# A change to a kernel

A Trainium2 kernel in raw Bass. Each change is traced through the code before it is run; then its result is given, and at the end why.

## The inputs

From the reference program:

~~~python
D_MODEL = 1024
BATCH = 1
SEQ = 512
DEPTH = 2
DEC_BATCH = 8
DEC_SEQ = 1
PAST_LEN = 2048
PAGE_SIZE = 128
HEAD_DIM = 64
N_HEADS_A = D_MODEL // 256
N_HEADS_B = D_MODEL // 256
N_HEADS_C = D_MODEL // 256
DK_B = 128
DV_B = 128
DIL_PATTERNS = ((128, 1), (512, 4), (2048, 16))
WIN_MAX = 2048
ROPE_THETA = 10000.0
CONV_K = 4
DELTA_CHUNK = 64
SB_BLOCK = 128
SB_QK_SCALE = 0.3
PEER_HEADS = 8
PEER_KEYS = 128
PEER_TOPK = 16
PEER_KEY_DIM = 128
PEER_EXPERTS = PEER_KEYS * PEER_KEYS
PEER_BLOCK = 128
RMS_EPS = 1e-6
A_W = N_HEADS_A * HEAD_DIM
B_QK = N_HEADS_B * DK_B
B_V = N_HEADS_B * DV_B
C_W = N_HEADS_C * HEAD_DIM
CONV_CH = 2 * B_QK + B_V
IN_SPLITS = (A_W, A_W, A_W, B_QK, B_QK, B_V, B_V, N_HEADS_B, N_HEADS_B, C_W, C_W, C_W)
N_IN = 3 * A_W + 2 * B_QK + 2 * B_V + 2 * N_HEADS_B + 3 * C_W
kernel_name = 'hybrid_dilated_delta_stickbreak_peer_step'
~~~

The reference program's inputs, by name, type and shape:

~~~text
x_prompt: float32 [1, 512, 1024]
x_sample: float32 [8, 1, 1024]
cache_win_k: float32 [2, 8, 2048, 4, 64]
cache_win_v: float32 [2, 8, 2048, 4, 64]
cache_sb_k: float32 [2, 160, 128, 4, 64]
cache_sb_v: float32 [2, 160, 128, 4, 64]
state_conv: float32 [2, 8, 3, 1536]
state_delta: float32 [2, 8, 4, 128, 128]
page_table: int32 [8, 16]
c_prompt: float32 [1, 1024]
c_sample: float32 [8, 1024]
w_ada: float32 [2, 1024, 6144]
b_ada: float32 [2, 6144]
norm1_g: float32 [2, 1024]
norm2_g: float32 [2, 1024]
w_in: float32 [2, 1024, 3592]
b_q_c: float32 [2, 256]
b_k_c: float32 [2, 256]
qnorm_a: float32 [2, 64]
knorm_a: float32 [2, 64]
conv_w: float32 [2, 4, 1536]
a_log: float32 [2, 4]
dt_bias: float32 [2, 4]
gnorm_b: float32 [2, 128]
w_out: float32 [2, 1024, 1024]
peer_wq: float32 [2, 1024, 1024]
peer_keys: float32 [2, 8, 2, 128, 64]
peer_u: float32 [2, 16384, 1024]
peer_v: float32 [2, 16384, 1024]
~~~

## The kernel

This version passes the check below. Parts that the changes do not touch are left out, as marked.

~~~python
from contextlib import ExitStack
import numpy as np
import concourse.bass as bass
from concourse import mybir
P = 128
D = 1024
KD = D // P
SEQ = 512
NT = SEQ // P
TILES = NT + 1
NB = 8
DEPTH = 2
HD = 64
# ... lines 14 to 16 left out
CONV_CH = 3 * NH * DK
CC = CONV_CH // P
KW = 4
# ... lines 20 to 22 left out
PH = 8
PK = 128
TOPK = 16
EXPERTS = PK * PK
SLOTS = PH * TOPK
# ... lines 28 to 31 left out
GBLK = 512
F32 = mybir.dt.float32
I32 = mybir.dt.int32
U32 = mybir.dt.uint32
ALU = mybir.AluOpType
ACT = mybir.ActivationFunctionType
AX = mybir.AxisListType.X
# ... lines 39 to 49 left out
def constants():
    c = np.zeros((P, CONST_W), np.float32)
    def put(name, a):
        lo, _ = CONST_AT[name]
# ... lines 54 to 74 left out
    half = HD // 2
# ... lines 76 to 106 left out
        self.sbuf, self.cols, self.at = sbuf, cols, 0
# ... lines 108 to 118 left out
def bc(ap, axis, n):
    u = ap.unsqueeze(axis)
    return u.broadcast_to([n if i == axis else s for i, s in enumerate(u.shape)])
def build(nc, ins, outs):
    x_prompt, x_sample = ins["x_prompt"], ins["x_sample"]
    with ExitStack() as ctx:
        def sem(name):
            return ctx.enter_context(nc.semaphore(name))
        arena_cols = 52800
        AR = Arena(ctx.enter_context(nc.sbuf_tensor("arena", [P, arena_cols], F32)), arena_cols)
        ps = [ctx.enter_context(nc.psum_tensor(f"bank{i}", [P, GBLK], F32)) for i in range(8)]
# ... lines 130 to 135 left out
        dve_own = sem("dve_own")
        act_own = sem("act_own")
        pool_own = sem("pool_own")
        pe2dve = sem("pe2dve")
        pe2act = sem("pe2act")
        dve2pe = sem("dve2pe")
        act2pe = sem("act2pe")
        dve2act = sem("dve2act")
        act2dve = sem("act2dve")
        act_free = sem("act_free")
        dve_free = sem("dve_free")
        dve2sp = sem("dve2sp")
        act2sp = sem("act2sp")
        dve2pool = sem("dve2pool")
        pool2dve = sem("pool2dve")
        pool2pe = sem("pool2pe")
        ring_free = sem("ring_free")
        GR = 8
        HALF = GR // 2
        gathered = [sem(f"gathered{i}") for i in range(GR)]
# ... lines 156 to 159 left out
        X = AR.room(TILES, D)
        CN = AR.room(CONST_W)
        MOD9 = AR.room(MOD)
        O = AR.room(TILES, D)
        CT = AR.room(KD, NB + 1)
        LB = AR.room(8)
        def cst(name, rows=P):
            lo, hi = CONST_AT[name]
            return CN[0:rows, lo:hi]
        ident = cst("ident")
        vec, act_, pe_ = nc.vector, nc.scalar, nc.tensor
# ... lines 171 to 174 left out
            def _(sp):
                sp.dma_start(CN, ins["consts"]).then_inc(loaded, 16)
                sp.dma_start(C9[0:NB, :], ins["c_sample"]).then_inc(loaded, 16)
                sp.dma_start(C9[NB:NB + 1, :], ins["c_prompt"]).then_inc(loaded, 16)
                sp.dma_start(X[:, 0:NT, :], x_prompt[0].rearrange("(t p) d -> p t d", p=P)).then_inc(loaded2, 16)
                sp.dma_start(X[0:NB, NT, :], x_sample.rearrange("b s d -> (b s) d")).then_inc(loaded2, 16)
                sp.wait_ge(loaded2, 32).then_inc(loaded2, -32)
            @block.vector
            def _(dve):
                vec.memset(LB, 0.0)
            @block.scalar
            def _(act):
                act.wait_ge(loaded, 48).then_inc(loaded, -48)
                act_.activation(C9[0:NB + 1, :], C9[0:NB + 1, :], ACT.Silu).then_inc(act2pe, 1)
                act.wait_ge(pe2act, 1).then_inc(pe2act, -1)
                act_.copy(CT, ps[0][:, 0:KD * (NB + 1)].rearrange("p (k n) -> p k n", k=KD))
            @block.tensor
            def _(pe):
                pe.wait_ge(act2pe, 1).then_inc(act2pe, -1)
                for k in range(KD):
                    last = pe_.transpose(ps[0][:, k * 9:k * 9 + 9], C9[0:9, k * P:(k + 1) * P], ident[0:9, 0:9])
                last.then_inc(pe2act, 1)
        AR.at = base_mark
        def modulation(l):
            mark = AR.at
            W = [AR.room(KD, GBLK) for _ in range(3)]
# ... lines 201 to 204 left out
            with nc.Block() as block:
# ... lines 206 to 227 left out
                def _(dve):
# ... lines 229 to 236 left out
                    for i, s in enumerate((1, 4)):
                        seg = MOD9[0:R9, s * D:(s + 1) * D]
                        vec.scalar_tensor_tensor(seg, seg, 1.0, NG[:, i, :], ALU.add, ALU.mult)
            AR.at = mark
        def norm(shift, HT):
# ... lines 242 to 244 left out
            SS = AR.room(TILES)
# ... lines 246 to 297 left out
        def project(l, HT, PA, PC, PZ, BA, BT, DB):
            mark = AR.at
            W = [AR.room(KD, GBLK) for _ in range(2)]
# ... lines 301 to 329 left out
                def _(sp):
                    for n, (lo, hi, _) in enumerate(chunks):
                        if n >= 2:
                            sp.wait_ge(freed[n - 2], 1).then_inc(freed[n - 2], -1)
                        sp.dma_start(W[n % 2][:, :, 0:hi - lo], wi[:, :, lo:hi]).then_inc(w_landed[n % 2], 16)
                    sp.wait_ge(freed[-2], 1).then_inc(freed[-2], -1)
                    sp.wait_ge(freed[-1], 1).then_inc(freed[-1], -1)
# ... lines 337 to 376 left out
                def _(pool):
                    nc.gpsimd.memset(BT[:, :, 0:3], 0.0)
            AR.at = mark
        def heads_of_a_and_c(l, PA, PC):
# ... lines 381 to 384 left out
            SS = AR.room(TILES, 8)
# ... lines 386 to 393 left out
                def _(act):
                    act.wait_ge(dve2act, 1).then_inc(dve2act, -1)
                    rsqrt(SS, SS, 1.0 / HD).then_inc(act2dve, 1)
# ... lines 397 to 440 left out
        def transpose_heads(PA, PC, QT):
            with nc.Block() as block:
                @block.tensor
                def _(pe):
                    for i in range(8):
                        src, lo = (PA, PC)[i // 4], (i % 4) * P
                        for t in range(NT):
                            last = pe_.transpose(ps[i][:, t * P:(t + 1) * P], src[:, t, lo:lo + P], ident)
                        last.then_inc(pe2act if i % 4 < 2 else pe2dve, 1)
                @block.scalar
                def _(act):
                    for i in (0, 1, 4, 5):
                        act.wait_ge(pe2act, 1).then_inc(pe2act, -1)
                        act_.mul(QT[:, i, :], ps[i][:, :], HD ** -0.5)
                @block.vector
                def _(dve):
                    for i in (2, 3, 6, 7):
                        dve.wait_ge(pe2dve, 1).then_inc(pe2dve, -1)
                        vec.tensor_copy(QT[:, i, :], ps[i][:, :])
# ... lines 460 to 462 left out
        def attend_a(QT, PA):
# ... lines 464 to 470 left out
            with nc.Block() as block:
                def scores(n):
                    i, h = items[n]
                    w = (i + 1) * P
                    pe_.matmul(ps[n % 2][:, 0:w], head_rows(QT, 0, h)[:, i * P:(i + 1) * P],
                               head_rows(QT, 2, h)[:, 0:w], start=True, stop=True).then_inc(pe2dve, 1)
# ... lines 477 to 521 left out
        def attend_c(QT, PC):
            mark = AR.at
            SP = [[AR.room(SEQ) for _ in range(NT)] for _ in range(2)]
            W = [[AR.room(SEQ) for _ in range(NT)] for _ in range(2)]
            E1 = [AR.room(SEQ) for _ in range(2)]
            items = [(h, ks) for h in range(NH) for ks in reversed(range(NT))]
            with nc.Block() as block:
                def scores(n, bank, start, stop):
                    h, ks = items[n]
                    return pe_.matmul(bank[:, 0:SEQ - ks * P], head_rows(QT, 6, h)[:, ks * P:(ks + 1) * P],
                                      head_rows(QT, 4, h)[:, ks * P:SEQ], start=start, stop=stop)
# ... lines 533 to 593 left out
        def convolve(l, BT):
            mark = AR.at
            CWR = AR.room(P, rows=KW * CC)
            CW = AR.room(KW, CC)
# ... lines 598 to 601 left out
            with nc.Block() as block:
                @block.sync
                def _(sp):
                    sp.dma_start(CWR, ins["conv_w"][l].rearrange("j (c p) -> (j c) p", p=P)).then_inc(loaded, 16)
                    sp.wait_ge(act2sp, 1).then_inc(act2sp, -1)
                    sp.dma_start(outs["conv_prompt"][l, 0].rearrange("j (c p) -> (j c) p", p=P), LAST).then_inc(stored, 16)
                    sp.wait_ge(stored, 16).then_inc(stored, -16)
# ... lines 609 to 630 left out
                def _(dve):
# ... lines 632 to 634 left out
                    for c in range(CC):
# ... lines 636 to 640 left out
                        for j in range(1, KW):
                            i_ = vec.scalar_tensor_tensor(t, BT[:, c, j:j + SEQ], CW[:, j, c:c + 1], t, ALU.mult, ALU.add)
# ... lines 643 to 665 left out
                def _(sp):
                    sp.dma_start(AL, ins["a_log"][l].partition_broadcast(P)).then_inc(loaded, 16)
                    sp.dma_start(DT, ins["dt_bias"][l].partition_broadcast(P)).then_inc(loaded, 16)
# ... lines 669 to 680 left out
                def _(dve):
                    dve.wait_ge(loaded, 32).then_inc(loaded, -32)
                    vec.tensor_tensor(A, BA[:, :, NH:2 * NH], bc(DT, 1, TILES), ALU.add).then_inc(dve2act, 1)
                    dve.wait_ge(act2dve, 1).then_inc(act2dve, -1)
                    vec.scalar_tensor_tensor(E, A, 0.0, E, ALU.max, ALU.add).then_inc(dve_own, 1)
                    vec.wait_ge(dve_own, 1).then_inc(dve_own, -1)
                    vec.scalar_tensor_tensor(G[:, 1], E, -1.0, bc(AL, 1, TILES), ALU.mult, ALU.mult)
# ... lines 688 to 777 left out
                def _(pool):
                    for n, (v, t) in enumerate(rounds):
                        if n >= 2:
                            pool.wait_ge(dve2pool, 1).then_inc(dve2pool, -1)
                        m = cst("levels")[:, v * P:(v + 1) * P]
                        nc.gpsimd.tensor_tensor(H4(LM[n % 2]), H4(L[:, t, :]), bc(m, 1, NH), ALU.mult).then_inc(pool2pe, 1)
                    pool.wait_ge(dve2pool, 2).then_inc(dve2pool, -2)
# ... lines 785 to 805 left out
                def _(act):
                    for n in range(len(rounds)):
                        act.wait_ge(pe2act, 1).then_inc(pe2act, -1)
                        act_.copy(YB[n % 2], ps[n % 2][:, :]).then_inc(act2pe, 1)
                @block.vector
                def _(dve):
                    for n, (v, t) in enumerate(rounds):
                        dve.wait_ge(pe2dve, 1).then_inc(pe2dve, -1)
                        dve.sem_inc(dve2pool, 1)
                        vec.tensor_tensor(R[:, t, :], R[:, t, :], ps[2 + n % 2][:, :], ALU.subtract)
                        vec.tensor_tensor(T[:, t, :], T[:, t, :], ps[4 + n % 2][:, :], ALU.subtract).then_inc(dve2pe, 1)
# ... lines 817 to 863 left out
                def _(sp):
                    sp.wait_ge(dve2sp, 1).then_inc(dve2sp, -1)
                    sp.dma_start(outs["delta_prompt"][l, 0].rearrange("h k v -> k h v"), H4(S)).then_inc(stored, 16)
                    sp.wait_ge(stored, 16).then_inc(stored, -16)
            AR.at = mark
        def gated_norm(l, PZ):
# ... lines 870 to 872 left out
            SS = AR.room(TILES * NH)
# ... lines 874 to 877 left out
                def _(sp):
                    sp.dma_start(GN, ins["gnorm_b"][l].partition_broadcast(P)).then_inc(loaded, 16)
                @block.scalar
                def _(act):
                    act_.activation(PZ, PZ, ACT.Silu).then_inc(act2dve, 1)
                    act.wait_ge(dve2act, 1).then_inc(dve2act, -1)
                    rsqrt(SS, SS, 1.0 / DK).then_inc(act2dve, 1)
# ... lines 885 to 901 left out
        def delta_sample(l, DB, G):
            mark = AR.at
            NP_ = NB * NH
            SC = AR.room(KW - 1, CONV_CH, rows=NB)
            CB = AR.room(KW, CONV_CH, rows=NB)
            ACC = AR.room(CONV_CH, rows=NB)
            TM = AR.room(CONV_CH, rows=NB)
            SS = AR.room(8, rows=NB)
# ... lines 910 to 922 left out
            with nc.Block() as block:
# ... lines 924 to 964 left out
                def _(dve):
# ... lines 966 to 968 left out
                    for j in range(KW - 1):
                        vec.tensor_tensor(TM, SC[:, j, :], CB[:, j, :], ALU.mult).then_inc(dve_own, 1)
                        vec.wait_ge(dve_own, 1).then_inc(dve_own, -1)
                        i_ = vec.tensor_tensor(ACC, ACC, TM, ALU.add)
# ... lines 973 to 1025 left out
        def attend_sample(l, mixer, SRC):
# ... lines 1027 to 1033 left out
            W = AR.room(NB * ns * NH)
# ... lines 1035 to 1055 left out
            with nc.Block() as block:
                @block.gpsimd
                def _(pool):
                    if mixer == "a":
                        for kb in KB:
                            nc.gpsimd.memset(kb[:, 3, 0:AW], 0.0)
                            last = nc.gpsimd.memset(kb[:, :, AW:AW + 1], 1.0)
                        last.then_inc(pool2dve, 1)
# ... lines 1064 to 1123 left out
                def _(dve):
                    for b in range(NB):
# ... lines 1126 to 1131 left out
                        vec.tensor_reduce(zb, kb.rearrange("p s (h e) -> p s h e", h=NH), AX, ALU.add).then_inc(dve_own, 1)
                        vec.wait_ge(dve_own, 1).then_inc(dve_own, -1)
                        dve.sem_inc(ring_free, 1)
                    if mixer == "a":
                        z3 = Z.rearrange("p (b m) -> p b m", b=NB)
                        vec.tensor_tensor(z3, z3, bc(cst("own_mask"), 1, NB), ALU.add).then_inc(dve2pe, 1)
                        dve.wait_ge(pe2dve, 1).then_inc(pe2dve, -1)
                        vec.tensor_reduce(MX[:, 0:1], ps[4][:, 0:P], AX, ALU.max).then_inc(dve2pe, 1)
                        dve.wait_ge(pe2dve, 1).then_inc(pe2dve, -1)
                        vec.tensor_reduce(MB.rearrange("p (b h) -> p b h", b=NB), ps[5][0:1, 0:P].rearrange("p (b s h) -> p b h s", b=NB, s=ns),
                                          AX, ALU.max).then_inc(dve2pe, 1)
                        dve.wait_ge(pe2dve, 1).then_inc(pe2dve, -1)
                        mb = ps[6][:, 0:NB * NH].rearrange("p (b h) -> p b h", b=NB)
                        vec.tensor_tensor(z4(W), z4(Z), bc(mb, 2, ns), ALU.subtract).then_inc(dve2act, 1)
                    else:
                        vec.engine_nop().then_inc(dve2act, 1)
                        dve.wait_ge(act2dve, 1).then_inc(act2dve, -1)
                        vec.scalar_tensor_tensor(W, Z, 0.0, W, ALU.max, ALU.add).then_inc(dve_own, 1)
                        vec.wait_ge(dve_own, 1).then_inc(dve_own, -1)
                        src = W
                        step, k = 1, 0
                        while step < ns:
# ... lines 1154 to 1157 left out
                            step, k, src = 2 * step, k + 1, dst
# ... lines 1159 to 1162 left out
                        last.then_inc(dve2pe, 1)
                    for b in range(NB):
                        dve.wait_ge(pe2dve, 1).then_inc(pe2dve, -1)
                        dve.sem_inc(ring_free, 1)
                        if mixer == "a":
                            vec.reciprocal(MX[0:NH, b:b + 1], ps[b % 2][0:NH, AW:AW + 1]).then_inc(dve_own, 1)
                            vec.wait_ge(dve_own, 1).then_inc(dve_own, -1)
                            vec.scalar_tensor_tensor(OD[b % 2], ps[b % 2][0:NH, 0:AW], MX[0:NH, b:b + 1], cst("head_diag", NH),
                                                     ALU.mult, ALU.mult).then_inc(dve2pe, 1)
                        else:
                            vec.tensor_tensor(OD[b % 2], ps[b % 2][0:NH, 0:AW], cst("head_diag", NH), ALU.mult).then_inc(dve2pe, 1)
            AR.at = mark
        def out_projection(l):
            mark = AR.at
            W = AR.room(KD, D)
            OT = AR.room(KD, SEQ + NB)
            GP = AR.room(D)
            TM = [AR.room(GBLK) for _ in range(2)]
            with nc.Block() as block:
                @block.sync
                def _(sp):
                    sp.dma_start(W, ins["w_out"][l].rearrange("(k p) n -> p k n", p=P)).then_inc(w_landed[0], 16)
                @block.tensor
                def _(pe):
# ... lines 1187 to 1190 left out
                    for g in range(2 * TILES):
                        t, half = g // 2, g % 2
# ... lines 1193 to 1201 left out
                    for g in range(2 * TILES):
                        t, half = g // 2, g % 2
                        rows = P if t < NT else NB
                        if g >= 2:
                            pe.wait_ge(dve_free, 1).then_inc(dve_free, -1)
                        for k in range(KD):
                            last = pe_.matmul(ps[2 + g % 2][0:rows, :], OT[:, k, t * P:t * P + rows], W[:, k, half * GBLK:(half + 1) * GBLK],
                                              start=(k == 0), stop=(k == KD - 1))
                        last.then_inc(pe2dve, 1)
                    pe.wait_ge(dve_free, 2).then_inc(dve_free, -2)
                @block.scalar
                def _(act):
                    act.wait_ge(pe2act, 1).then_inc(pe2act, -1)
                    act_.copy(GP[:, 0:GBLK], ps[6][:, :])
                    act_.copy(GP[:, GBLK:D], ps[7][:, :]).then_inc(act2dve, 1)
                    for g in range(2 * TILES):
                        t, half = g // 2, g % 2
                        rows = P if t < NT else NB
                        act.wait_ge(pe2act, 1).then_inc(pe2act, -1)
                        act_.copy(OT[:, half * 4:half * 4 + 4, t * P:t * P + rows],
                                  ps[g % 2][:, :].rearrange("p (j n) -> p j n", j=4)[:, :, 0:rows]).then_inc(act_free, 1)
                @block.vector
                def _(dve):
                    dve.wait_ge(act2dve, 1).then_inc(act2dve, -1)
                    for g in range(2 * TILES):
                        t, half = g // 2, g % 2
                        rows = P if t < NT else NB
                        c = slice(half * GBLK, (half + 1) * GBLK)
                        gate = GP[:, c] if t < NT else MOD9[0:NB, 2 * D + half * GBLK:2 * D + (half + 1) * GBLK]
                        dve.wait_ge(pe2dve, 1).then_inc(pe2dve, -1)
                        vec.tensor_tensor(TM[g % 2][0:rows, :], ps[2 + g % 2][0:rows, :], gate, ALU.mult).then_inc(dve_own, 1)
                        vec.wait_ge(dve_own, 1).then_inc(dve_own, -1)
                        dve.sem_inc(dve_free, 1)
                        vec.tensor_tensor(X[0:rows, t, c], X[0:rows, t, c], TM[g % 2][0:rows, :], ALU.add)
            AR.at = mark
        def peer(l):
            mark = AR.at
            IDX = AR.room(TILES, SLOTS)
            IDI = AR.room(TILES, SLOTS).bitcast(I32)
            GT = AR.room(TILES, SLOTS)
            GP = AR.room(D)
            SS = AR.room(TILES * PH)
            mark2 = AR.at
            HT = AR.room(KD, SEQ + NB)
            norm(3, HT)
            W = AR.room(KD, D)
# ... lines 1248 to 1253 stand in the diff
                def _(sp):
                    for h in range(PH):
                        sp.dma_start(KR[:, h, :].rearrange("p (x k) -> p x k", x=2), keys[h].rearrange("x e k -> e x k")).then_inc(loaded, 16)
                    sp.dma_start(W, ins["peer_wq"][l].rearrange("(k p) n -> p k n", p=P)).then_inc(w_landed[0], 16)
                @block.gpsimd
                def _(pool):
                    nc.gpsimd.memset(KBD, 0.0).then_inc(pool2dve, 1)
                @block.tensor
                def _(pe):
                    for i in range(2):
                        last = pe_.matmul(ps[6 + i][:, :], cst("row8", NB + 1), MOD9[0:NB + 1, 5 * D + i * GBLK:5 * D + (i + 1) * GBLK],
                                          start=True, stop=True)
                    last.then_inc(pe2act, 1)
                    pe.wait_ge(loaded, 16 * PH).then_inc(loaded, -(16 * PH))
                    for h in range(PH):
# ... lines 1269 to 1271 left out
                    for h in range(PH):
                        if h >= 2:
                            pe.wait_ge(act_free, 1).then_inc(act_free, -1)
                        for k in range(KD):
                            pe_.matmul(ps[2 + h % 2][:, :], W[:, k, h * P:(h + 1) * P], HT[:, k, 0:SEQ], start=(k == 0), stop=(k == KD - 1))
                        for k in range(KD):
                            last = pe_.matmul(ps[4 + h % 2][:, 0:NB], W[:, k, h * P:(h + 1) * P], HT[:, k, SEQ:SEQ + NB],
                                              start=(k == 0), stop=(k == KD - 1))
# ... lines 1280 to 1282 left out
                def _(act):
                    act.wait_ge(pe2act, 1).then_inc(pe2act, -1)
                    act_.copy(GP[:, 0:GBLK], ps[6][:, :])
                    act_.copy(GP[:, GBLK:D], ps[7][:, :])
                    for h in range(PH):
                        act.wait_ge(pe2act, 1).then_inc(pe2act, -1)
                        act_.copy(QT[:, h, 0:SEQ], ps[2 + h % 2][:, :])
                        act_.copy(QT[:, h, SEQ:SEQ + NB], ps[4 + h % 2][:, 0:NB]).then_inc(act_free, 1)
                @block.vector
                def _(dve):
                    dve.wait_ge(pool2dve, 1).then_inc(pool2dve, -1)
                    dve.wait_ge(pe2dve, 1).then_inc(pe2dve, -1)
                    for i in range(2):
# ... lines 1296 to 1308 stand in the diff
            BV = AR.room(PH, TOPK)
            BI = AR.room(PH, TOPK)
# ... lines 1311 to 1319 stand in the diff
                        rows = P if t < NT else NB
                        if t >= 1:
                            pe.wait_ge(dve_free, 1).then_inc(dve_free, -1)
                        for h in range(PH):
                            last = pe_.matmul(ps[h // 2][0:rows, (h % 2) * 256:(h % 2) * 256 + 256], QT[:, h, t * P:t * P + rows],
# ... lines 1325 to 1378 stand in the diff
                        vec.tensor_copy(AF[r], AI[r].bitcast(U32)).then_inc(dve_own, 1)
                        vec.wait_ge(dve_own, 1).then_inc(dve_own, -1)
                        vec.tensor_scalar(AI[r].bitcast(U32), bi, 15, None, ALU.bitwise_and).then_inc(dve_own, 1)
                        vec.wait_ge(dve_own, 1).then_inc(dve_own, -1)
# ... lines 1383 to 1388 stand in the diff
                            for h in range(PH):
                                e_h = EQ[r, h * 256:(h + 1) * 256].rearrange("p (k j) -> p k j", j=TOPK)
# ... lines 1391 to 1396 stand in the diff
                        vec.wait_ge(dve_own, 1).then_inc(dve_own, -1)
# ... lines 1398 to 1483 stand in the diff
                    sel = bc(cst("slot_of_row"), 1, PH)
                    for i in range(2):
                        v = JK[:, i * SLOTS:(i + 1) * SLOTS].rearrange("p (h k) -> p h k", h=PH)
                        vec.tensor_tensor(v, ps[2 + i][:, 0:SLOTS].rearrange("p (h k) -> p h k", h=PH), sel, ALU.mult).then_inc(dve_own, 1)
                        vec.wait_ge(dve_own, 1).then_inc(dve_own, -1)
                        vec.tensor_reduce(IW[:, i * PH:(i + 1) * PH], v, AX, ALU.add).then_inc(dve_own, 1)
                        vec.wait_ge(dve_own, 1).then_inc(dve_own, -1)
# ... lines 1491 to 1512 stand in the diff
                        vec.tensor_tensor(TM[0:NB, :], ps[4 + i][0:NB, :], MOD9[0:NB, 5 * D + i * GBLK:5 * D + (i + 1) * GBLK], ALU.mult).then_inc(dve_own, 1)
                        vec.wait_ge(dve_own, 1).then_inc(dve_own, -1)
# ... lines 1515 to 1537 stand in the diff
            @block.sync
            def _(sp):
                sp.dma_start(nc_page_table, ins["page_table"].rearrange("b j -> (b j)").unsqueeze(0)).then_inc(loaded, 16)
                sp.wait_ge(loaded, 16).then_inc(loaded, -16)
        with nc.Fori(0, DEPTH) as l:
            mark = AR.at
            modulation(l)
# ... lines 1545 to 1547 left out
            BT = AR.room(CC, SEQ + 3)
            DB = AR.room(CONV_CH)
            inner = AR.at
            PA = AR.room(TILES, 3 * AW)
            PC = AR.room(TILES, 3 * AW)
            inner2 = AR.at
            with nc.Block() as block:
                @block.gpsimd
                def _(pool):
                    for a in (PA, PC, PZ, BA, O):
                        nc.gpsimd.memset(a[:, NT, :], 0.0)
            HT = AR.room(KD, SEQ + NB)
# ... lines 1560 to 1582 left out
            def _(sp):
                sp.dma_start(outs["y_prompt"][0].rearrange("(t p) d -> p t d", p=P), X[:, 0:NT, :]).then_inc(stored, 16)
                sp.dma_start(outs["y_sample"].rearrange("b s d -> (b s) d"), X[0:NB, NT, :]).then_inc(stored, 16)
                sp.wait_ge(stored, 32).then_inc(stored, -32)
# ... lines 1587 to 1596 left out
def kernel(**inputs):
# ... lines 1598 to 1602 left out
    arrays, ins, outs = {}, {}, {}
    for name in _INS + ["consts"]:
        a = constants() if name == "consts" else _np.ascontiguousarray(inputs[name])
        arrays[f"in_{name}_dram"] = a
        ins[name] = nc.dram_tensor(f"in_{name}_dram", a.shape, _mybir.dt.from_np(a.dtype), kind="ExternalInput").ap()
    for name, shape in _OUTS:
        outs[name] = nc.dram_tensor(f"out_{name}_dram", shape, _mybir.dt.from_np(_np.dtype("float32")), kind="ExternalOutput").ap()
# ... lines 1610 to 1612 left out
~~~

## The check

Each version is built for the chip and then run in the instruction-level simulator with its race detector on. The run must end, and the outputs must be finite and agree with the reference within bounds. A version can fail by a data race, a semaphore race, a deadlock, NaN or inf, wrong values, a read of memory that it has not written, or a refusal by the build. The simulator fills memory that was never written with NaN and refuses most reads of bytes that still belong to an earlier tile.

## Change 1, to the kernel above

~~~diff
--- before.py
+++ after.py
@@ -1248,6 +1248,7 @@
             KR = AR.room(PH, P)
             KBD = AR.room(PH, 2 * PK)
             QT = AR.room(PH, SEQ + NB)
+            QT_end = AR.at
             keys = ins["peer_keys"][l]
             with nc.Block() as block:
                 @block.sync
@@ -1296,13 +1297,19 @@
                         src = ps[i][:, :].rearrange("p (h e) -> p h e", h=4)
                         vec.tensor_copy(KBD[0:HD, 4 * i:4 * i + 4, 0:PK], src[0:HD])
                         vec.tensor_copy(KBD[HD:P, 4 * i:4 * i + 4, PK:2 * PK], src[HD:P])
-            AR.at = mark2 + KD * (SEQ + NB)
+            AR.at = mark2
+            assert QT_end <= arena_cols
+            G_ = [AR.room(D) for _ in range(GR)]
+            IS = [AR.room(HALF).bitcast(I32) for _ in range(2)]
+            A8 = AR.room(GR)
+            AV = AR.room(SLOTS)
+            assert AR.at <= mark2 + KD * (SEQ + NB) + KD * D + PH * P
+            AR.at = QT_end
             SC = AR.room(2 * PH, PK)
             SC2 = AR.room(2 * PH, PK)
-            keep = AR.at
-            assert keep <= mark2 + KD * (SEQ + NB) + KD * D
-            AR.at = mark2 + KD * (SEQ + NB) + KD * D + PH * P + PH * 2 * PK + PH * (SEQ + NB)
-            SC3 = AR.room(PH, 2 * PK)
+            CA = SC.rearrange("p g e -> p (g e)").rearrange("p (h e) -> p h e", h=PH)
+            SC3 = SC2.rearrange("p g e -> p (g e)").rearrange("p (h e) -> p h e", h=PH)
+            EQ = SC2.rearrange("p g e -> p (g e)")
             TV = AR.room(2 * PH, TOPK)
             TI = AR.room(2 * PH, TOPK)
             TF = AR.room(2 * PH, TOPK)
@@ -1311,9 +1318,40 @@
             AF = AR.room(SLOTS)
             BF = AR.room(SLOTS)
             AI = AR.room(SLOTS)
-            CA = AR.room(PH, TOPK * TOPK)
-            EQ = SC3.rearrange("p h e -> p (h e)")
-            with nc.Block() as block:
+            ACC = [AR.room(D) for _ in range(2)]
+            JK = ACC[1]
+            XD = SC.rearrange("p g e -> p (g e)")[:, 0:D]
+            TM = SC2.rearrange("p g e -> p (g e)")[:, 0:GBLK]
+            IW = AR.room(2 * PH)
+            IWI = AR.room(PH).bitcast(I32)
+            tables = [ins[n].rearrange("l e d -> (l e) d") for n in ("peer_u", "peer_v")]
+            per_layer = 2 * (NT * (SLOTS // GR) + 1) * 16
+            SEGS = 8
+            PER = SLOTS // GR // SEGS
+            with nc.Block() as block:
+                @block.gpsimd
+                def _(pool):
+                    pool.sem_inc(ring_free, GR - 1)
+                    for t in range(NT):
+                        pool.wait_ge(dve2pool, 1).then_inc(dve2pool, -1)
+                        for which in range(2):
+                            with pool.Fori(0, SLOTS // GR) as i:
+                                for half in range(2):
+                                    pool.wait_ge(ring_free, HALF).then_inc(ring_free, -HALF)
+                                    nc.gpsimd.tensor_copy(IS[half], IDI[:, t, bass.ds(i * GR + half * HALF, HALF)]).then_inc(pool_own, 1)
+                                    pool.wait_ge(pool_own, 1).then_inc(pool_own, -1)
+                                    for j in range(HALF):
+                                        pool.indirect_dma_start(G_[half * HALF + j], None, tables[which],
+                                                                bass.IndirectOffsetOnAxis(ap=IS[half][:, j:j + 1], axis=0)).then_inc(gathered[half * HALF + j], 16)
+                    pool.wait_ge(dve2pool, 1).then_inc(dve2pool, -1)
+                    for which in range(2):
+                        pool.wait_ge(ring_free, GR - 1).then_inc(ring_free, -(GR - 1))
+                        for j in range(GR):
+                            if j == GR - 1:
+                                pool.wait_ge(ring_free, 1).then_inc(ring_free, -1)
+                            pool.indirect_dma_start(G_[j], None, tables[which],
+                                                    bass.IndirectOffsetOnAxis(ap=IWI[:, j:j + 1], axis=0)).then_inc(gathered[j], 16)
+                    pool.wait_ge(ring_free, GR).then_inc(ring_free, -GR)
                 @block.tensor
                 def _(pe):
                     for t in range(TILES):
@@ -1325,54 +1363,77 @@
                                               KBD[:, h, :], start=True, stop=True)
                         last.then_inc(pe2act, 1)
                     pe.wait_ge(dve_free, 1).then_inc(dve_free, -1)
+                    pe.wait_ge(dve2pe, 1).then_inc(dve2pe, -1)
+                    for i in range(2):
+                        pe_.matmul(ps[i][:, :], cst("replicate", NB), O[0:NB, NT, i * GBLK:(i + 1) * GBLK], start=True, stop=True)
+                    pe_.matmul(ps[2][:, 0:SLOTS], cst("replicate", NB), IDX[0:NB, NT, :], start=True, stop=True)
+                    pe_.matmul(ps[3][:, 0:SLOTS], cst("replicate", NB), GT[0:NB, NT, :], start=True, stop=True).then_inc(pe2dve, 1)
+                    pe.wait_ge(dve2pe, 1).then_inc(dve2pe, -1)
+                    for i in range(2):
+                        last = pe_.matmul(ps[4 + i][0:NB, :], cst("gather8"), ACC[0][:, i * GBLK:(i + 1) * GBLK], start=True, stop=True)
+                    last.then_inc(pe2dve, 1)
                 @block.scalar
                 def _(act):
-                    for t in range(TILES):
+                    def scores(t):
                         rows = P if t < NT else NB
                         act.wait_ge(pe2act, 1).then_inc(pe2act, -1)
-                        if t >= 1:
-                            act.wait_ge(dve2act, 1).then_inc(dve2act, -1)
                         for i in range(4):
                             last = act_.copy(SC[0:rows, 4 * i:4 * i + 4, :], ps[i][0:rows, :].rearrange("p (a e) -> p a e", a=4))
                         last.then_inc(act2dve, 1)
-                    act.wait_ge(dve2act, 2).then_inc(dve2act, -2)
-                    for t in range(TILES):
+                    def gate_exp(t):
                         rows = P if t < NT else NB
+                        act.wait_ge(dve2act, 1).then_inc(dve2act, -1)
                         act_.activation(GT[0:rows, t, :], GT[0:rows, t, :], ACT.Exp).then_inc(act2dve, 1)
-                @block.vector
-                def _(dve):
-                    for t in range(TILES):
+                    scores(0)
+                    gate_exp(0)
+                    for t in range(NT):
+                        scores(t + 1)
+                        act.wait_ge(dve2act, 1).then_inc(dve2act, -1)
+                        act_.activation(AV, AV, ACT.Gelu).then_inc(act2dve, 1)
+                        gate_exp(t + 1)
+                    act.wait_ge(dve2act, 1).then_inc(dve2act, -1)
+                    act_.activation(A8, A8, ACT.Gelu).then_inc(act2dve, 1)
+                @block.vector
+                def _(dve):
+                    def choose(t):
                         r = slice(0, P if t < NT else NB)
-                        dve.wait_ge(act2dve, 1).then_inc(act2dve, -1)
-                        dve.sem_inc(dve_free, 1)
-                        def best(src, spare, val, idx, groups_):
-                            for g in range(groups_):
+                        def best(src, spare, val, idx, n):
+                            for g in range(n):
                                 i_ = vec.max(val[r, g, 0:8], src[r, g, :])
                             i_.then_inc(dve_own, 1)
                             vec.wait_ge(dve_own, 1).then_inc(dve_own, -1)
-                            for g in range(groups_):
-                                vec.max_index(idx[r, g, 0:8].bitcast(U32), val[r, g, 0:8], src[r, g, :])
+                            yield
+                            for g in range(n):
+                                i_ = vec.max_index(idx[r, g, 0:8].bitcast(U32), val[r, g, 0:8], src[r, g, :])
+                            i_.then_inc(dve_own, 1)
+                            vec.wait_ge(dve_own, 1).then_inc(dve_own, -1)
+                            yield
+                            for g in range(n):
                                 i_ = vec.match_replace(spare[r, g, :], val[r, g, 0:8], src[r, g, :], -3.0e38)
                             i_.then_inc(dve_own, 1)
                             vec.wait_ge(dve_own, 1).then_inc(dve_own, -1)
-                            for g in range(groups_):
+                            yield
+                            for g in range(n):
                                 i_ = vec.max(val[r, g, 8:16], spare[r, g, :])
                             i_.then_inc(dve_own, 1)
                             vec.wait_ge(dve_own, 1).then_inc(dve_own, -1)
-                            for g in range(groups_):
+                            yield
+                            for g in range(n):
                                 i_ = vec.max_index(idx[r, g, 8:16].bitcast(U32), val[r, g, 8:16], spare[r, g, :])
                             i_.then_inc(dve_own, 1)
                             vec.wait_ge(dve_own, 1).then_inc(dve_own, -1)
-                        best(SC, SC2, TV, TI, 2 * PH)
-                        dve.sem_inc(dve2act, 1)
+                        dve.wait_ge(act2dve, 1).then_inc(act2dve, -1)
+                        dve.sem_inc(dve_free, 1)
+                        yield from best(SC, SC2, TV, TI, 2 * PH)
                         vec.tensor_copy(TF[r], TI[r].bitcast(U32)).then_inc(dve_own, 1)
                         vec.wait_ge(dve_own, 1).then_inc(dve_own, -1)
+                        yield
                         for h in range(PH):
                             i_ = vec.tensor_tensor(CA[r, h, :].rearrange("p (a b) -> p a b", a=TOPK), bc(TV[r, 2 * h, :], 2, TOPK),
                                                    bc(TV[r, 2 * h + 1, :], 1, TOPK), ALU.add)
                         i_.then_inc(dve_own, 1)
                         vec.wait_ge(dve_own, 1).then_inc(dve_own, -1)
-                        best(CA, SC3, BV, BI, PH)
+                        yield from best(CA, SC3, BV, BI, PH)
                         bi = BI[r].rearrange("p h k -> p (h k)").bitcast(U32)
                         vec.tensor_scalar(AI[r].bitcast(U32), bi, 4, None, ALU.logical_shift_right).then_inc(dve_own, 1)
                         vec.wait_ge(dve_own, 1).then_inc(dve_own, -1)
@@ -1383,6 +1444,7 @@
                         vec.tensor_copy(BF[r], AI[r].bitcast(U32)).then_inc(dve_own, 1)
                         vec.wait_ge(dve_own, 1).then_inc(dve_own, -1)
                         for i, pos in enumerate((AF, BF)):
+                            yield
                             eq = EQ[r].rearrange("p (m j) -> p m j", j=TOPK)
                             vec.tensor_tensor(eq, bc(pos[r], 2, TOPK), bc(cst("iota16")[r], 1, SLOTS), ALU.is_equal).then_inc(dve_own, 1)
                             vec.wait_ge(dve_own, 1).then_inc(dve_own, -1)
@@ -1391,6 +1453,7 @@
                                 i_ = vec.tensor_tensor(e_h, e_h, bc(TF[r, 2 * h + i, :], 1, TOPK), ALU.mult)
                             i_.then_inc(dve_own, 1)
                             vec.wait_ge(dve_own, 1).then_inc(dve_own, -1)
+                            yield
                             vec.tensor_reduce(pos[r], eq, AX, ALU.add).then_inc(dve_own, 1)
                             vec.wait_ge(dve_own, 1).then_inc(dve_own, -1)
                         vec.scalar_tensor_tensor(IDX[r, t, :], AF[r], float(PK), BF[r], ALU.mult, ALU.add).then_inc(dve_own, 1)
@@ -1398,86 +1461,57 @@
                         vec.tensor_scalar(IDX[r, t, :], IDX[r, t, :], LB[r, 0:1], None, ALU.add).then_inc(dve_own, 1)
                         vec.wait_ge(dve_own, 1).then_inc(dve_own, -1)
                         vec.tensor_copy(IDI[r, t, :], IDX[r, t, :])
-                        vec.tensor_tensor(GT[r, t, :].rearrange("p (h k) -> p h k", h=PH), BV[r], bc(BV[r, :, 0], 2, TOPK), ALU.subtract).then_inc(dve_own, 1)
-                        vec.wait_ge(dve_own, 1).then_inc(dve_own, -1)
-                    dve.sem_inc(dve2act, 1)
-                    for t in range(TILES):
-                        rows = P if t < NT else NB
+                        gt = GT[r, t, :].rearrange("p (h k) -> p h k", h=PH)
+                        vec.tensor_tensor(gt, BV[r], bc(BV[r, :, 0], 2, TOPK), ALU.subtract).then_inc(dve2act, 1)
+                        yield
                         dve.wait_ge(act2dve, 1).then_inc(act2dve, -1)
-                        gt = GT[0:rows, t, :].rearrange("p (h k) -> p h k", h=PH)
-                        s8 = SS[0:rows, t * PH:(t + 1) * PH]
-                        vec.tensor_reduce(s8, gt, AX, ALU.add).then_inc(dve_own, 1)
-                        vec.wait_ge(dve_own, 1).then_inc(dve_own, -1)
-                        vec.reciprocal(s8, s8).then_inc(dve_own, 1)
-                        vec.wait_ge(dve_own, 1).then_inc(dve_own, -1)
-                        vec.tensor_tensor(gt, gt, bc(s8, 2, TOPK), ALU.mult)
-            AR.at = mark2
-            G_ = [AR.room(D) for _ in range(GR)]
-            IS = [AR.room(HALF).bitcast(I32) for _ in range(2)]
-            A8 = [AR.room(GR) for _ in range(2)]
-            AV = AR.room(SLOTS)
-            ACC = [AR.room(D) for _ in range(2)]
-            JK = AR.room(D)
-            XD = AR.room(D)
-            TM = AR.room(GBLK)
-            IW = AR.room(2 * PH)
-            IWI = AR.room(PH).bitcast(I32)
-            tables = [ins[n].rearrange("l e d -> (l e) d") for n in ("peer_u", "peer_v")]
-            per_layer = 2 * (NT * (SLOTS // GR) + 1) * 16
-            with nc.Block() as block:
-                def gather_all(pool, which, index):
-                    with pool.Fori(0, SLOTS // GR) as i:
-                        for half in range(2):
-                            pool.wait_ge(ring_free, HALF).then_inc(ring_free, -HALF)
-                            nc.gpsimd.tensor_copy(IS[half], index(i, half)).then_inc(pool_own, 1)
-                            pool.wait_ge(pool_own, 1).then_inc(pool_own, -1)
-                            for j in range(HALF):
-                                pool.indirect_dma_start(G_[half * HALF + j], None, tables[which],
-                                                        bass.IndirectOffsetOnAxis(ap=IS[half][:, j:j + 1], axis=0)).then_inc(gathered[half * HALF + j], 16)
-                @block.gpsimd
-                def _(pool):
-                    pool.sem_inc(ring_free, GR)
-                    for t in range(NT):
-                        for which in range(2):
-                            gather_all(pool, which, lambda i, half: IDI[:, t, bass.ds(i * GR + half * HALF, HALF)])
-                    pool.wait_ge(dve2pool, 1).then_inc(dve2pool, -1)
-                    for which in range(2):
-                        pool.wait_ge(ring_free, GR).then_inc(ring_free, -GR)
-                        for j in range(GR):
-                            pool.indirect_dma_start(G_[j], None, tables[which],
-                                                    bass.IndirectOffsetOnAxis(ap=IWI[:, j:j + 1], axis=0)).then_inc(gathered[j], 16)
-                    pool.wait_ge(ring_free, GR).then_inc(ring_free, -GR)
-                @block.vector
-                def _(dve):
+                        vec.tensor_reduce(SS[r, 0:PH], gt, AX, ALU.add).then_inc(dve_own, 1)
+                        vec.wait_ge(dve_own, 1).then_inc(dve_own, -1)
+                        vec.reciprocal(SS[r, 0:PH], SS[r, 0:PH]).then_inc(dve_own, 1)
+                        vec.wait_ge(dve_own, 1).then_inc(dve_own, -1)
+                        vec.tensor_tensor(gt, gt, bc(SS[r, 0:PH], 2, TOPK), ALU.mult).then_inc(dve2pool if t < NT else dve2pe, 1)
+                    for _ in choose(0):
+                        pass
                     done = 0
                     for t in range(NT):
-                        with dve.Fori(0, SLOTS // GR) as i:
-                            for j in range(GR):
-                                dve.wait_ge(gathered[j], l * per_layer + (i * 16 + (done + 16)))
-                                vec.tensor_tensor_reduce(JK, G_[j], O[:, t, :], 1.0, 0.0, ALU.mult, ALU.add, A8[0][:, j:j + 1]).then_inc(dve_own, 1)
-                                dve.wait_ge(dve_own, 1).then_inc(dve_own, -1)
-                                dve.sem_inc(ring_free, 1)
-                            vec.tensor_copy(AV[:, bass.ds(i * GR, GR)], A8[0]).then_inc(dve_own, 1)
-                            vec.wait_ge(dve_own, 1).then_inc(dve_own, -1)
+                        nxt = choose(t + 1)
+                        for seg in range(SEGS):
+                            with dve.Fori(seg * PER, (seg + 1) * PER) as i:
+                                for j in range(GR):
+                                    dve.wait_ge(gathered[j], l * per_layer + (i * 16 + (done + 16)))
+                                    vec.tensor_tensor_reduce(G_[j], G_[j], O[:, t, :], 1.0, 0.0, ALU.mult, ALU.add, A8[:, j:j + 1]).then_inc(ring_free, 1)
+                                vec.engine_nop().then_inc(dve_own, 1)
+                                vec.wait_ge(dve_own, 1).then_inc(dve_own, -1)
+                                vec.tensor_copy(AV[:, bass.ds(i * GR, GR)], A8).then_inc(dve_own, 1)
+                                vec.wait_ge(dve_own, 1).then_inc(dve_own, -1)
+                            next(nxt, None)
                         done += SLOTS // GR * 16
-                        vec.engine_nop().then_inc(dve2act, 1)
+                        dve.sem_inc(dve2act, 1)
                         dve.wait_ge(act2dve, 1).then_inc(act2dve, -1)
                         vec.tensor_tensor(AV, AV, GT[:, t, :], ALU.mult)
+                        vec.memset(ACC[1], 0.0)
                         vec.memset(ACC[0], 0.0).then_inc(dve_own, 1)
                         vec.wait_ge(dve_own, 1).then_inc(dve_own, -1)
-                        with dve.Fori(0, SLOTS // GR) as i:
-                            vec.tensor_copy(A8[0], AV[:, bass.ds(i * GR, GR)]).then_inc(dve_own, 1)
-                            vec.wait_ge(dve_own, 1).then_inc(dve_own, -1)
-                            for j in range(GR):
-                                dve.wait_ge(gathered[j], l * per_layer + (i * 16 + (done + 16)))
-                                vec.scalar_tensor_tensor(ACC[0], G_[j], A8[0][:, j:j + 1], ACC[0], ALU.mult, ALU.add).then_inc(dve_own, 1)
-                                dve.wait_ge(dve_own, 1).then_inc(dve_own, -1)
-                                dve.sem_inc(ring_free, 1)
+                        for seg in range(SEGS):
+                            dve.sem_inc(dve_own, 1)
+                            with dve.Fori(seg * PER, (seg + 1) * PER) as i:
+                                for j in range(GR):
+                                    dve.wait_ge(gathered[j], l * per_layer + (i * 16 + (done + 16)))
+                                    a = ACC[j % 2]
+                                    vec.scalar_tensor_tensor(a, G_[j], AV[:, bass.ds(i * GR + j, 1)], a, ALU.mult, ALU.add).then_inc(dve_own, 1)
+                                    dve.wait_ge(dve_own, 1).then_inc(dve_own, -1)
+                                    dve.sem_inc(ring_free, 1)
+                            dve.wait_ge(dve_own, 1).then_inc(dve_own, -1)
+                            next(nxt, None)
                         done += SLOTS // GR * 16
+                        vec.tensor_tensor(ACC[0], ACC[0], ACC[1], ALU.add).then_inc(dve_own, 1)
+                        vec.wait_ge(dve_own, 1).then_inc(dve_own, -1)
                         vec.tensor_tensor(ACC[0], ACC[0], GP, ALU.mult).then_inc(dve_own, 1)
                         vec.wait_ge(dve_own, 1).then_inc(dve_own, -1)
                         vec.tensor_tensor(X[:, t, :], X[:, t, :], ACC[0], ALU.add).then_inc(dve_own, 1)
                         vec.wait_ge(dve_own, 1).then_inc(dve_own, -1)
+                        for _ in nxt:
+                            pass
                     dve.wait_ge(pe2dve, 1).then_inc(pe2dve, -1)
                     for i in range(2):
                         vec.tensor_copy(XD[:, i * GBLK:(i + 1) * GBLK], ps[i][:, :])
@@ -1491,22 +1525,24 @@
                     vec.tensor_copy(IWI, IW[:, 0:PH]).then_inc(dve2pool, 1)
                     for j in range(GR):
                         dve.wait_ge(gathered[j], l * per_layer + (done + 16))
-                        vec.tensor_tensor_reduce(JK, G_[j], XD, 1.0, 0.0, ALU.mult, ALU.add, A8[0][:, j:j + 1]).then_inc(dve_own, 1)
-                        vec.wait_ge(dve_own, 1).then_inc(dve_own, -1)
-                        dve.sem_inc(ring_free, 1)
+                        vec.tensor_tensor_reduce(G_[j], G_[j], XD, 1.0, 0.0, ALU.mult, ALU.add, A8[:, j:j + 1]).then_inc(ring_free, 1)
                     done += 16
-                    vec.engine_nop().then_inc(dve2act, 1)
+                    dve.sem_inc(ring_free, 1)
+                    vec.engine_nop().then_inc(dve_own, 1)
+                    vec.wait_ge(dve_own, 1).then_inc(dve_own, -1)
+                    dve.sem_inc(dve2act, 1)
                     dve.wait_ge(act2dve, 1).then_inc(act2dve, -1)
-                    vec.tensor_tensor(A8[0], A8[0], IW[:, PH:2 * PH], ALU.mult).then_inc(dve_own, 1)
+                    vec.tensor_tensor(A8, A8, IW[:, PH:2 * PH], ALU.mult).then_inc(dve_own, 1)
                     vec.wait_ge(dve_own, 1).then_inc(dve_own, -1)
                     vec.memset(ACC[0], 0.0).then_inc(dve_own, 1)
                     vec.wait_ge(dve_own, 1).then_inc(dve_own, -1)
                     for j in range(GR):
                         dve.wait_ge(gathered[j], l * per_layer + (done + 16))
-                        vec.scalar_tensor_tensor(ACC[0], G_[j], A8[0][:, j:j + 1], ACC[0], ALU.mult, ALU.add).then_inc(dve_own, 1)
-                        vec.wait_ge(dve_own, 1).then_inc(dve_own, -1)
-                        dve.sem_inc(ring_free, 1)
-                    vec.engine_nop().then_inc(dve2pe, 1)
+                        vec.scalar_tensor_tensor(ACC[0], G_[j], A8[:, j:j + 1], ACC[0], ALU.mult, ALU.add).then_inc(dve_own, 1)
+                        vec.wait_ge(dve_own, 1).then_inc(dve_own, -1)
+                        if j < GR - 1:
+                            dve.sem_inc(ring_free, 1)
+                    dve.sem_inc(dve2pe, 1)
                     dve.wait_ge(pe2dve, 1).then_inc(pe2dve, -1)
                     for i in range(2):
                         c = slice(i * GBLK, (i + 1) * GBLK)
@@ -1515,23 +1551,6 @@
                         vec.tensor_tensor(X[0:NB, NT, c], X[0:NB, NT, c], TM[0:NB, :], ALU.add).then_inc(dve_own, 1)
                         vec.wait_ge(dve_own, 1).then_inc(dve_own, -1)
                     vec.tensor_scalar(LB, LB, float(EXPERTS), None, ALU.add)
-                @block.scalar
-                def _(act):
-                    for t in range(NT):
-                        act.wait_ge(dve2act, 1).then_inc(dve2act, -1)
-                        act_.activation(AV, AV, ACT.Gelu).then_inc(act2dve, 1)
-                    act.wait_ge(dve2act, 1).then_inc(dve2act, -1)
-                    act_.activation(A8[0], A8[0], ACT.Gelu).then_inc(act2dve, 1)
-                @block.tensor
-                def _(pe):
-                    for i in range(2):
-                        pe_.matmul(ps[i][:, :], cst("replicate", NB), O[0:NB, NT, i * GBLK:(i + 1) * GBLK], start=True, stop=True)
-                    pe_.matmul(ps[2][:, 0:SLOTS], cst("replicate", NB), IDX[0:NB, NT, :], start=True, stop=True)
-                    pe_.matmul(ps[3][:, 0:SLOTS], cst("replicate", NB), GT[0:NB, NT, :], start=True, stop=True).then_inc(pe2dve, 1)
-                    pe.wait_ge(dve2pe, 1).then_inc(dve2pe, -1)
-                    for i in range(2):
-                        last = pe_.matmul(ps[4 + i][0:NB, :], cst("gather8"), ACC[0][:, i * GBLK:(i + 1) * GBLK], start=True, stop=True)
-                    last.then_inc(pe2dve, 1)
             AR.at = mark
         nc_page_table = AR.room(NB * PAGES, rows=1).bitcast(I32)
         with nc.Block() as block:
~~~

### Trace

1. The diff, in order.
 - `QT_end` is recorded. `G_`, `IS`, `A8`, `AV` lie at `mark2`, over `HT` and part of `W`. `SC`, `SC2` go after `QT_end`. `CA` aliases `SC`; `SC3` and `EQ` alias `SC2`.
 - `ACC` holds two buffers, `JK = ACC[1]`, `XD` lies in `SC`, `TM` in `SC2`. Constants are `SEGS` and `PER`.
 - The gather block merges into the top-k block. Pool starts `ring_free` at `GR - 1` and waits on `dve2pool` per tile. The sample part splits its wait into 7 and 1.
 - PE gains the replicate and gather8 matmuls behind `dve2pe`. ACT interleaves `scores`, `gate_exp` and Gelu.
 - DVE turns the top-k into the generator `choose`, stepped between `Fori` segments. The u loop increments `ring_free` on completion; the v loop lags by one on `dve_own`.
 - The sample tail changes its `ring_free` increments. The old scalar and tensor bodies are removed.

2. Memory. `G_` takes 8*1024 = 8192 columns, `IS` 16, `A8` 8, `AV` 128: 8344 in all. The assert allows 8*520 + 8192 + 1024 = 13376, so `KBD` and `QT`, still read by PE, lie beyond. `HT`, `W` and `KR` belong to the earlier block. The end of the new layout is roughly 2072 columns above the old one. `CONST_W` and the surrounding marks are left out, so the total cannot be formed; no printed line shows an overflow.

3. Could `scores(t+1)` overwrite `SC` while `CA` is being read? ACT runs `gate_exp(t)` first, which waits for the `dve2act` raised by the `gt` subtraction. That comes after `best(CA, ...)` and both `EQ` passes, each closed by a `dve_own` wait. PE refills banks 0 to 3 only after `dve_free`, raised after `act2dve` reports the copy. Closed.

4. Does ACT's order match DVE's? `choose` yields 4 + 1 + 4 + 4 + 1 = 14 times. The u pass makes 8 `next` calls, so it stops at the eighth yield, in the second `best`. Then DVE raises `dve2act` for Gelu. The v pass makes 8 more calls: the fourteenth yield follows the `gt` increment, the fifteenth call waits for Exp and finishes, the sixteenth returns None. ACT expects scores, Gelu, Exp in exactly that order. `dve2pool` is raised by `choose(0)` to `choose(3)` and by `IWI`: five, against five waits. `dve2pe` is raised by `choose(4)` and once at the tail, against two PE waits. Closed.

5. Does the DVE read its own results too early? In the u pass, `engine_nop` reaches the engine; the Trainium skill's VectorE page says so, and the PSUM page calls the queue strict FIFO. Its `dve_own` wait follows the eight reduces before `A8` is copied. In the v pass, `dve.sem_inc(dve_own, 1)` gives one credit. After op j, j + 1 waits have passed, so at least j completions have arrived and op j-1 is finished. Op j+1 uses `ACC[(j+1) % 2]`, last written by op j-1. GR is even, so the parity holds over iterations. The final wait of each segment drains the credit to 0 before `choose` resumes. Closed.

6. Does the lagged `ring_free` let Pool overwrite a live slot? Batch k (4 gathers) needs 7 + N >= 4(k+1), so N >= 4k - 3. It overwrites items up to 4k - 5, needing 4k - 4 completions. N increments in the v pass mean at least N - 1 completions: 4k - 4, exactly enough. For k = 0 the value goes 7 to 3. For k = 1 the reduce of `G_[0]` brings 4 and it goes to 0. For k = 2, N >= 5. No stall either: item 4k is wanted when 4k increments exist. Closed.

7. The balance over the prompt tiles. Each pass has 8 segments of `PER` = 128/8/8 = 2 iterations and 8 items, or 128 increments. Four tiles and two passes give 1024. Pool takes 4*2*16*2*4 = 1024. The value left is 7.

8. The sample tail, by hand. For `which` = 0, `pool.wait_ge(ring_free, GR - 1)` takes 7, leaving 0, and slots 0 to 6 are gathered. The j = 7 wait takes 1 from DVE's first reduce. The eight u reduces give 8, and `dve.sem_inc(ring_free, 1)` gives a ninth. Nine less one is 8.

9. That ninth increment is not tied to the last reduce. Can slot 7 be overwritten early? For `which` = 1 Pool takes 7, possible with reduces 0 to 6 complete plus the plain increment. Only slots 0 to 6 are refilled. The j = 7 wait needs the remaining increment, so slot 7's reduce is complete by then. The value is 0.

10. The v sample loop: `if j < GR - 1: dve.sem_inc(ring_free, 1)` runs for j = 0 to 6, which gives 7. Pool ends with `pool.wait_ge(ring_free, GR).then_inc(ring_free, -GR)`, which asks for 8. Is another increment due? After the loop DVE executes `dve.sem_inc(dve2pe, 1)`, the `pe2dve` wait, the `X` update and the `LB` addition; none raises `ring_free`. Neither PE nor ACT touches it. In total: supply 7 + 1024 + 8 + 1 + 7 = 1047, demand 1024 + 8 + 8 + 8 = 1048.

11. Could a value left from `attend_sample` supply the missing one? Its Pool lines do not touch `ring_free`; its sync lines are left out. The version before starts at `GR` = 8, adds 1024 + 8 + 8 = 1040 and takes 1048, so `peer` was balanced and neither used nor left a count. Nothing printed suggests a standing surplus of one. The Pool engine therefore sits at 7 for ever, and the block cannot end in the first layer.

12. Weighing. The aliases, the two-accumulator lag and the slot reuse are closed by their waits. The mixed plain and completion increments in step 9 come nearest to a semaphore fault, but all come from DVE and the counts protect the slots. The final Pool wait is short by one on every schedule, so the forecast is a hang at the end of `peer` in layer 0.

Verdict before the run: it deadlocks (chance of passing: 4 in 100).

### Result

The version failed with a semaphore race.

~~~text
SemaphoreRace: Pool (I-9699) waits for semaphore $124 ring_free >= 7, which can be met by DVE (I-16745) (incremented it to 1), DVE (I-16746) (incremented it to 2), DVE (I-16747) (incremented it to 3), DVE (I-16748) (incremented it to 4), DVE (I-16749) (incremented it to 5), DVE (I-16750) (incremented it to 6), DVE (I-16751) (incremented it to 7) and also by DVE (I-16745) (incremented it to 1), DVE (I-16746) (incremented it to 2), DVE (I-16747) (incremented it to 3), DVE (I-16748) (incremented it to 4), DVE (I-16749) (incremented it to 5), DVE (I-16750) (incremented it to 6), DVE (I-15399) (incremented it to 8): on hardware the wait may pass after either.
~~~

## Trying a fix

Pool's `ring_free >= 7` is the `which` = 1 sample wait. Its `j == GR - 1` predecessor took the first u reduce's increment, so I-16745 to I-16751 fit reduces 1 to 7, raising the count to 1 to 7. I-15399, which brings 8, fits the added plain `dve.sem_inc(ring_free, 1)`. No wait separates it from reduce 7's completion, so reduces 1 to 6 plus that increment can also make 7. Step 9 saw the loose order but called it safe by the total. The plain increment must follow the existing `dve_own` wait behind `engine_nop`, leaving it for Pool's last slot. Step 10's shortage is separate and real: supply 1047, demand 1048, because `if j < GR - 1` withholds the eighth v increment. It must be given too; the final wait then covers all eight reads.

~~~diff
--- before.py
+++ after.py
@@ -1528,7 +1528,7 @@
                         vec.tensor_tensor_reduce(G_[j], G_[j], XD, 1.0, 0.0, ALU.mult, ALU.add, A8[:, j:j + 1]).then_inc(ring_free, 1)
                     done += 16
+                    vec.engine_nop().then_inc(dve_own, 1)
+                    vec.wait_ge(dve_own, 1).then_inc(dve_own, -1)
                     dve.sem_inc(ring_free, 1)
-                    vec.engine_nop().then_inc(dve_own, 1)
-                    vec.wait_ge(dve_own, 1).then_inc(dve_own, -1)
                     dve.sem_inc(dve2act, 1)
                     dve.wait_ge(act2dve, 1).then_inc(act2dve, -1)
@@ -1541,6 +1541,5 @@
                         vec.scalar_tensor_tensor(ACC[0], G_[j], A8[:, j:j + 1], ACC[0], ALU.mult, ALU.add).then_inc(dve_own, 1)
                         vec.wait_ge(dve_own, 1).then_inc(dve_own, -1)
-                        if j < GR - 1:
-                            dve.sem_inc(ring_free, 1)
+                        dve.sem_inc(ring_free, 1)
                     dve.sem_inc(dve2pe, 1)
                     dve.wait_ge(pe2dve, 1).then_inc(pe2dve, -1)
~~~

The wait for 7 can now be met only by reduces 1 to 7; the plain increment follows their completion and serves the wait for 1. The v increments follow that one in DVE order, so they cannot race with it. Supply becomes 7 + 1024 + 8 + 1 + 8 = 1048, equal to demand, so each layer starts from 0. No space changes. The remaining risk is a fault later in the tail or in the second layer, which the first stop hid. Chance of passing: 87 in 100.

The patched version passed the check.

The pass bears out the two hunks together; no run tried either alone, so the predicted hang was never seen by itself, and the patched version was not run on a chip. The patch cures both faults. The count for slot 7's refill now also waits for the `engine_nop` to complete. The shortage could instead be mended by lowering Pool's final wait and its decrement to `GR - 1` (not tried).

## Why change 1 failed

The deciding rule is the message's: one wait must not be met by different sets of increments when nothing orders them. A count left out of the wait is safe if it is ordered after the wait or after the counts that the wait took. The plain increment was ordered after neither. The Trainium skill's PSUM page says a sequencer instruction waits only for dispatch. Before the change each u reduce was followed by its own `dve_own` wait and then a plain `dve.sem_inc(ring_free, 1)`.

The second rule is that the increments must supply what Pool's waits take; the version before gave one after each sample v operation.

For this race only the checker objects. Either set includes reduce 6, Pool then refills only slots 0 to 6, and slot 7 needs one more count. The failing version would still hang on a chip by its missing final increment (not run).

The trace in hindsight. Step 9 stood at the right place. It noted that the ninth increment "is not tied to the last reduce", then closed because slot 7's reduce is complete before its refill. That answers whether data is lost, not whether one wait can be met by different increments, which the check lists as its own failure. Step 12 repeated this, on the ground that "all come from DVE and the counts protect the slots". One engine does not suffice, since a completion increment and a sequencer increment that stands after it are unordered without a wait or an explicit drain between them. The line order, `dve.sem_inc(ring_free, 1)` before `vec.engine_nop().then_inc(dve_own, 1)`, showed it.

Step 10's count holds, and the patched version has no such shortage. Step 12 ranked this hang first, but Pool meets the ambiguous `GR - 1` wait before the final `GR` wait, so the race is reported earlier.

To carry over. Where a change raises one semaphore both on instruction completion and by a plain `sem_inc` on the same engine, look at each wait that either could help to meet without needing both. A plain increment that stands after the completions must be ordered after those that the wait counts, as by a completion wait between them, or after the wait itself. The check asks for this even when the counts keep the data safe.
